# A change to a kernel

A Trainium2 kernel in raw Bass. Each change is traced through the code before it is run; then its result is given, and at the end why.

## The inputs

From the reference program:

~~~python
D_MODEL = 1024
BATCH = 1
SEQ = 1024
DEPTH = 2
N_MIXERS = 3
POOL_WINDOWS = (2, 4, 8, 16)
POOL_GROUPS = len(POOL_WINDOWS)
POOL_GROUP_DIM = D_MODEL // POOL_GROUPS
SGU_CHUNK = 128
SGU_WIDTH = D_MODEL
SGU_HEAD_DIM = 128
SGU_HEADS = SGU_WIDTH // SGU_HEAD_DIM
MLA_HEADS = 16
MLA_Q_LORA = 256
MLA_KV_LORA = 128
MLA_NOPE = 128
MLA_ROPE = 64
MLA_V = 128
ROPE_THETA = 10000.0
Q_BLOCK = 128
D_FF = 4 * D_MODEL
RMS_EPS = 1e-6
LN_EPS = 1e-5
MAX_POS_OFFSET = 4096
N_POOL_LAYERS = len(range(0, DEPTH, N_MIXERS))
N_SGU_LAYERS = len(range(1, DEPTH, N_MIXERS))
N_MLA_LAYERS = len(range(2, DEPTH, N_MIXERS))
DEPTH_2 = 1
GRID_W = 64
HEAD_DIM = 64
D_MIX = D_MODEL
A_HEADS = 8
A_KV_HEADS = 2
B_HEADS = 8
A_WIDTH = A_HEADS * HEAD_DIM
A_KV_WIDTH = A_KV_HEADS * HEAD_DIM
B_WIDTH = B_HEADS * HEAD_DIM
SPLITS = (A_WIDTH, A_KV_WIDTH, A_KV_WIDTH, A_WIDTH, B_WIDTH, B_WIDTH, B_WIDTH, B_WIDTH)
D_IN = sum(SPLITS)
AXIS_DIM = HEAD_DIM // 2
ROPE_PAIRS = AXIS_DIM // 2
def setup_inputs(seed=0):
    out = dict(first_inputs(seed))
    for name, value in second_inputs(seed + 1).items():
        if name != "x":
            out[name + "_2"] = value
    return out
def setup_inputs(seed=0):
    import zlib
    import numpy as np
    out = dict(_drawn_inputs(seed))
    spreads = {}
    factors = {'sgu_ln_g': 4.222,
     'sgu_ln_b': 8.0,
     'sgu_b_s': 2.808,
     'norm_gain_2': 8.0,
     'q_norm_a_2': 8.0,
     'k_norm_a_2': 8.0,
     'na_rpb_2': 35.89,
     'final_norm_gain_2': 7.776}
    for name, (base, spread) in spreads.items():
        noise = np.random.default_rng([zlib.crc32(name.encode()), seed]).standard_normal(out[name].shape)
        drawn = base * np.exp(spread * noise) if base else spread * noise
        out[name] = __import__('jax').numpy.asarray(drawn.astype(out[name].dtype))
    for name, factor in factors.items():
        out[name] = (out[name] * factor).astype(out[name].dtype)
    return out
~~~

## The kernel

This version passes the check below. Parts that the changes do not touch are left out, as marked.

~~~python
import concourse.bass as bass
import numpy as np
from concourse import mybir
F32 = mybir.dt.float32
F32R = mybir.dt.float32r
ALU = mybir.AluOpType
ACT = mybir.ActivationFunctionType
AX_X = mybir.AxisListType.X
P = 128
S = 1024
D = 1024
KT = D // P
NH = 2
H = S // NH
F = 4 * D
UC = 256
UNIT = KT * UC
# ... lines 18 to 21 left out
A_BANKS, D_BANKS = 2, 4
# ... lines 23 to 40 left out
NPASS = len(PASSES)
# ... lines 42 to 44 left out
PRODUCTS = (("S1", "T1", "D", True), ("A11", "B11", "A", True), ("S2", "T2", "B", True), ("S3", "T3", "C", True),
# ... lines 46 to 69 left out
STEPS = ("spatial_load start opening prepare ahead split weights_lo ada mods norm pool up down values normalise_v spatial gates mix "
         "resplit spill project rotation heads v_a silu plain vals attend_start attend attend_end split_x last_unit last "
         "c_again combine first_up first_tile first_sums fetch ops fast fetched_ada loads passes finish").split()
class Tally:
# ... lines 74 to 93 left out
    def loop(self, eng, count, per, body):
        start = dict(self.n)
        with eng.Fori(0, count) as i:
# ... lines 97 to 99 left out
        for name in self.n:
            assert name == "uc" or self.n[name] == start[name] + per.get(name, 0), name
            self.n[name] = start[name] + count * per.get(name, 0)
# ... lines 103 to 177 left out
def reach(eng, sem, count):
    if not isinstance(count, int) or count > 0:
        eng.wait_ge(sem, count)
def build(nc, x_in, cols_in, const_in, c_in, ada_w, ada_t, pool_w, sgu_in, sgu_ws, sgu_bs, sgu_out, w1, w2,
# ... lines 182 to 201 left out
    both = sb("both", [P, 4])
# ... lines 203 to 212 left out
    Whi = sb("Whi", [P, 2, UNIT], F32R)
# ... lines 214 to 302 left out
    PS_ALL = nc.alloc_psum_tensor("banks", [P, 8, H], F32)
    A, Dn, B6, B7 = PS_ALL[:, 0:2, :], PS_ALL[:, 2:6, :], PS_ALL[:, 6, :], PS_ALL[:, 7, :]
    SB_, TP, OB = PS_ALL[:, 0:4, :], PS_ALL[:, 4:6, :], PS_ALL[:, 6:8, :]
# ... lines 306 to 315 left out
    def normed_tile(which, n):
        return X[:, n % KT, half(n // KT)] if which in (1, 3) else NB[:, n % 4, :]
# ... lines 318 to 331 left out
    def operand_at(base, q, t=None):
        if q == 0 and t == NPASS - 1:
            q = 7
        slot, at = (base, q) if q < 4 else (1 - base, q - 4)
        return Whi[:, slot, at * H:(at + 1) * H], Wlo[:, slot, at * H:(at + 1) * H]
# ... lines 337 to 339 left out
        at = {(0, "S1"): 4 * UC, (0, "S2"): 5 * UC, (0, "S4"): 6 * UC, (1, "S1"): 6 * UC}.get((t, name))
# ... lines 341 to 356 left out
        s, at = (T.n["u"] + 2 + n % RAW // 4) % STAGES, n % 4 * H
# ... lines 358 to 369 left out
    def sq_tile(order, i):
        if order == "blocks":
# ... lines 372 to 387 left out
        at = 3 * KT + KH2 + k
# ... lines 389 to 393 left out
    def stats(hf, order="down"):
        if hf == 1 and order in ("pooled", "blocks"):
            return PS_ALL[:, 5 if order == "pooled" else 2, :]
        return (B6, A[:, 1, :])[hf]
    def pair_of(hf, v):
        return stats(hf, "blocks")[:, 0:8].rearrange("p (t v) -> p v t", v=2)[:, v, :]
    def tile(order, i):
        return (i // KT, i % KT) if order == "down" else (i % 4 // 2, 2 * (i // 4) + i % 2)
    def row_of(order, i):
        return 2 * OUT_ORDER[i // 4] + (0, 1, 1, 0)[i % 4] if order == "blocks" else tile(order, i)[1]
    def sums(order, hf):
        if order == "blocks":
# ... lines 406 to 409 left out
    def summed(order):
        return KT - 2 if order in ("pooled", "blocks") else KT - 1
# ... lines 412 to 421 left out
    def last_weights(c):
        if c < 2:
            slot = LAST_SLOT if c == 0 else 1 - LAST_SLOT
            return Whi[:, slot, :], Wlo[:, slot, :]
# ... lines 426 to 447 left out
    std_ready, both_ready, std1_ready = sem("std_ready"), sem("both_ready"), sem("std1_ready")
    x_rescaled = sem("x_rescaled")
    r1_own, r1_ready = sem("r1_own"), sem("r1_ready")
    rstd_own, rstd_ready = sem("rstd_own"), sem("rstd_ready")
# ... lines 452 to 536 left out
    def walk(eng, parts):
        do = {**dict.fromkeys(STEPS, nothing), **parts}
        T = Tally()
# ... lines 540 to 565 left out
        def norm(which, order="down"):
            do["norm"](T, which, order)
            count_norm(which == 4, order)
            T.add(b=16, h=16, g=1)
        def count_norm(dual=False, order="down"):
            T.add(q=2 * KT, s=0 if dual else adds(order, 2 * KT - 1),
                  st=2 * KT if dual else 6 if order in ("pooled", "blocks") else 4, n=2)
        do["start"](T)
        do["opening"](T)
        T.add(q=KT)
        do["pool"](T)
        T.add(u=21, ada=8, mod=4, w=2, c=1, b=16, g=1, d=16)
        T.n["un"] = T.n["u"]
        def mlp(l, after, then):
# ... lines 580 to 640 left out
            for t in range(NPASS):
                do["passes"](T, gate, l, t, base, then)
# ... lines 643 to 648 left out
        T.add(sp=1)
        norm(1, "pooled")
        mlp(0, src_values(0, 0), 2)
        do["spill"](T)
        T.add(sp=1)
        norm(2, "blocks")
# ... lines 655 to 672 left out
        T.add(c=4)
# ... lines 674 to 689 left out
        T.add(h=2 * KT)
        for j in range(4):
            step("project", src_in(sgu_out, j + 1) if j < 3 else src_in(w1[1], 0), dict(d=4),
                 j, mod[:, 1, 2 * KT:3 * KT], j == 0, 3)
        T.add(sp=1)
        norm(3, "project")
        mlp(1, src_in(w_in2, 0), 4)
        do["spill"](T)
        T.add(sp=1)
        norm(4, "blocks")
        ahead = [src_in(w_in2, c) for c in range(1, 13)] + [src_in(w_out2, c) for c in range(4)]
        for T.lead in range(2):
            do["ahead"](T, ahead[T.lead])
        T.lead = 2
# ... lines 704 to 708 left out
        T.add(c=-1)
        do["v_a"](T)
        T.add(a=2, c=1)
        step("silu", nxt(3), dict(a=4), 0)
        stores("vals", 0, P, P)
        T.add(d=8, o=8, ol=8)
# ... lines 715 to 742 left out
        T.add(x=2 * KT, d=16, h=2 * KT)
# ... lines 744 to 746 left out
    def load_head(eng, T, kind, i, e, what, ahead=0):
# ... lines 748 to 773 left out
    with block:
        @block.sync
        def _(sync):
# ... lines 777 to 907 left out
            def passes(T, gate, l, t, base, then):
# ... lines 909 to 938 left out
            def norm(T, which, order):
                if order == "blocks":
                    sync.wait_ge(stat_done, T("st", 2 * KT if which == 4 else 6))
# ... lines 942 to 950 left out
            def project(T, j, gate, first, then=None):
# ... lines 952 to 1040 left out
            walk(sync, dict(start=start, ahead=load, ada=lambda T, l, cc, q: load(T, src_ada(l, cc, q)),
                            split=load, opening=opening, pool=pool, spill=spill, fetch=fetch, first_tile=first_tile, fast=fast, passes=passes,
                            values=values, gates=gates,
                            split_x=split_x, project=project, norm=norm, spatial_load=spatial, c_again=c_again, rotation=rotation, finish=finish,
                            heads=heads, silu=silu, vals=vals, plain=plain, attend_start=attend_start, attend=attend))
        @block.gpsimd
        def _(pool):
# ... lines 1048 to 1059 left out
            def add_squares(T, order, i):
# ... lines 1061 to 1070 left out
                if order == "blocks" and k == 1:
# ... lines 1072 to 1090 left out
            def squares_of(T, j):
                for i in range(4 * j, 4 * j + 4):
                    add_squares(T, "pooled", i)
# ... lines 1094 to 1146 left out
            def passes(T, gate, l, t, base, then):
# ... lines 1148 to 1156 left out
                if then == 2:
                    for i in range(*{NPASS - 2: (0, 4), NPASS - 1: (4, 16)}.get(t, (0, 0))):
                        add_squares(T, "blocks", i)
            def project(T, j, gate, first, then=None):
                for i in range(4 * j, 4 * j + 4):
                    add_squares(T, "project", i)
# ... lines 1163 to 1242 left out
            walk(pool, dict(start=start, pool=pool_step, fast=fast, passes=passes,
                            spatial=spatial, project=project, heads=heads, attend=attend,
                            attend_end=attend_end, last=last))
        @block.scalar
        def _(act):
# ... lines 1248 to 1250 left out
            def split(T, src):
# ... lines 1252 to 1257 left out
                nc.scalar.activation(Whi[:, T.n["w"] % 2, :], stage[:, s, :], ACT.Copy).then_inc(w_hi, 1)
            def square(T, order, i, dual=False, flip=0):
                hf, k = tile(order, i)
                if order == "blocks":
# ... lines 1262 to 1268 left out
                else:
                    last_hf, last_k = tile(order, i - 2)
                    if last_k >= summed(order):
                        act.wait_ge(stat_done, T("st", 3 * last_hf + last_k - 4 if order == "pooled" else 2 * last_hf + 2))
# ... lines 1273 to 1275 left out
            def deviation(T, order, hf, dual=False):
                act.wait_ge(set_ready, 6)
                act.wait_ge(stat_done, T("st", complete(order, hf) if dual else (3 if order in ("pooled", "blocks") else 2) * (hf + 1)))
# ... lines 1279 to 1286 left out
            def norm_hi(T, which, n):
                hf, k = n // KT, n % KT
                shift = 0.0 if which == 4 else mod[:, which // 2, (which % 2) * 3 * KT + k:(which % 2) * 3 * KT + k + 1]
                act.wait_ge(tb_ready, T("b", n + 1))
                nc.scalar.activation(Hhi[:, k, half(hf)], normed_tile(which, n), ACT.Identity, bias=shift).then_inc(hi_done, 1)
            def completed(T, order, i, at, then):
                act.wait_ge(d_free, at)
                square(T, order, i, then == 4, 6 if then == 1 else 0)
            def opening(T):
                act.wait_ge(set_ready, 6)
                nc.scalar.activation(root[:], epsc[:, 0:1], ACT.Sqrt)
                for k in range(KT):
                    act.wait_ge(x_filled[k], 16)
                    nc.scalar.activation(XSQ[:, k, :], X[:, k, :], ACT.Square).then_inc(sq_done, 1)
                for hf in range(NH):
                    act.wait_ge(x_sum, hf + 1)
                    nc.scalar.activation(std1[:, hf, :], stats(hf)[:, 0:4], ACT.Sqrt, scale=1.0 / D,
                                         bias=epsc[:, 0:1]).then_inc(x_std, 1)
                act.wait_ge(c_row_in, 16)
                nc.scalar.activation(acc[:], acc[:], ACT.Silu).then_inc(c_ready, 1)
                nc.scalar.activation(root[:], epsc[:, 0:1], ACT.Sqrt)
                copy_row(0)
                copy_row(1)
            def copy_row(cc):
                act.wait_ge(row_ready, cc + 1)
                act.wait_ge(unit_done, 4 * cc + 4)
                for h in range(2):
                    nc.scalar.activation((rows[0:1, cc, half(h)] if cc < 2 else row2[0:1, 0, half(h)]),
                                         row_bank(cc, h), ACT.Copy).then_inc(row_copied, 1)
            def scaled(n):
                k = pooled_tile(n)
                act.wait_ge(po_ready, n + 1)
                nc.scalar.activation(PG[:, k, :], PO[:, k, :], ACT.Identity, scale=gain[:, 0, k:k + 1],
                                     bias=shift[:, k:k + 1]).then_inc(pooled_g, 1)
            def pool(T):
                act.wait_ge(gain_ready, 1)
                act.wait_ge(x_sum, NH)
                act.wait_ge(shift_ready, 1)
                for n in range(5):
                    scaled(n)
                copy_row(2)
                for n in range(5, KT):
                    scaled(n)
                squares_of(T, 0)
                squares_of(T, 1)
                act.wait_ge(stage_in[20 % STAGES], 16 * (20 // STAGES + 1))
                act.wait_ge(mod_done, 2)
                for h in range(2):
                    at = slice(h * UNIT // 2, (h + 1) * UNIT // 2)
                    nc.scalar.activation(Whi[:, 1, at], stage[:, 20 % STAGES, at], ACT.Copy).then_inc(w_hi, 1)
                squares_of(T, 2)
                squares_of(T, 3)
            def squares_of(T, j):
                for i in range(4 * j, 4 * j + 4):
                    completed(T, "pooled", i, i + 1, 1)
                    if i == 14:
                        deviation(T, "pooled", 0)
# ... lines 1344 to 1350 stand in the diff
                    norm_hi(T, which, n)
            def pass_hi(T, l, t, base, q):
                n = NPASS * l + t
                if q == 0:
                    act.wait_ge(pass_in[t % 2], 16 * (NPASS // 2 * l + t // 2 + 1))
                if PRODUCTS[q][0] in ("S1", "S3", "S2", "S4"):
                    act.wait_ge(ps_sums, 4 * n + ("S1", "S3", "S2", "S4").index(PRODUCTS[q][0]) + 1)
                nc.scalar.activation(pass_columns(t, operand_at(base, q, t)[0]), pass_source(T, t, q), ACT.Copy).then_inc(ps_hi, 1)
            def right_hi(T, l, p, q):
                n = len(SIDES) * p + q
                act.wait_ge(raw_in[n % RAW], 16 * (len(SIDES) * CHUNKS // RAW * l + n // RAW + 1))
                nc.scalar.activation(right_side(SIDES[q], p % KH2)[0], raw_tile(T, n), ACT.Copy).then_inc(raw_hi, 1)
            def passes(T, gate, l, t, base, then):
                o = PASSES[t][0]
                steps = right_steps(t)
                for q in order_of(t):
                    act.wait_ge(pass_done, done_by(l, t, q))
                    if q == 1 and t == FIRST_PASS[o]:
                        if t == 2:
                            act.wait_ge(t_stored["T3"], 16 * PAIRS * (l + 1))
                        nc.scalar.activation(UT[:, o, :], fast_bank("A", t), ACT.Copy).then_inc(u_begun, 1)
                    if t + 1 < NPASS:
                        pass_hi(T, l, t + 1, base, q)
                    if t == 0 and q == 0:
                        for p, r in right_steps(-1)[len(SIDES)]:
                            right_hi(T, l, p, r)
                    for p, r in steps[q]:
                        right_hi(T, l, p, r)
                    if t == NPASS - 1 and q == 3:
                        s = T.n["u"] % STAGES
                        act.wait_ge(stage_in[s], T.fill() * 16)
                        nc.scalar.activation(Whi[:, T.n["w"] % 2, :], stage[:, s, :], ACT.Copy).then_inc(w_hi, 1)
                    if t == NPASS - 1 and q == 0:
                        deviation(T, "blocks", 0, then == 4)
                    for i in SQUARED[then].get((t, q), ()):
                        block_square(T, l, i, then)
                for p, r in steps[len(SIDES)]:
                    right_hi(T, l, p, r)
                if t == NPASS - 1:
                    block_square(T, l, 15, then)
            def block_square(T, l, i, then):
                act.wait_ge(evicted, finished(l, i))
                square(T, "blocks", i, then == 4)
            def project(T, j, gate, first, then=None):
                if j == 0 and then is not None:
                    act.wait_ge(set_ready, 6)
                    nc.scalar.activation(root[:], epsc[:, 0:1], ACT.Sqrt)
                if then is not None:
                    for i in range(4):
                        completed(T, "project", 4 * j + i, T("d", i + 1), then)
# ... lines 1401 to 1640 left out
            walk(act, dict(start=start, prepare=prepare, v_a=v_a, split=split, opening=opening,
                           norm=norm, pool=pool, passes=passes, values=values, gates=gates,
                           combine=combine, first_tile=first_tile, ops=ops, fast=fast,
                           normalise_v=normalise_v, resplit=resplit, project=project, heads=heads,
                           split_x=split_x, last_unit=last_unit, last=last, vals=vals, silu=silu, plain=plain, attend=attend, attend_end=attend_end))
        @block.vector
        def _(dve):
# ... lines 1648 to 1675 left out
            def weights_lo(T, u, w, first, after):
# ... lines 1677 to 1679 left out
                ins = nc.vector.tensor_tensor(Wlo[:, w % 2, at], stage[:, u % STAGES, at],
                                              Whi[:, w % 2, at].bitcast(F32), ALU.subtract)
                if after == 2:
                    ins.then_inc(unit_done, 1)
            def make_gain(T, which):
                if which == 4:
# ... lines 1686 to 1691 left out
                l, sc = which // 2, (which % 2) * 3 * KT + KT
                dve.wait_ge(mod_done, T("mod"))
                nc.vector.scalar_tensor_tensor(out=gain[:, which, :], in0=mod[:, l, sc:sc + KT], scalar=1.0,
                                               in1=col(("mix_g", "mlp_g")[which % 2] + str(l)), op0=ALU.add,
                                               op1=ALU.mult).then_inc(gain_ready, 1)
            def invert(T, hf, dual=False):
                if dual:
                    dve.wait_ge(stat_done, T("st", complete("blocks", hf)))
                    reach(dve, std_ready, T("n", hf))
                    dve.wait_ge(std1_ready, hf + 1)
                    nc.vector.tensor_scalar(out=both[:], in0=pair_of(hf, 0), scalar1=EPS, scalar2=None,
                                            op0=ALU.mult).then_inc(dve_own, 1)
                    own[0] += 1
                    dve.wait_ge(dve_own, own[0])
                    nc.vector.tensor_tensor(both[:], both[:], pair_of(hf, 1), ALU.add) \
                        .then_inc(both_ready, 1)
                dve.wait_ge(std_ready, T("n", hf + 1))
                reach(dve, rstd_ready, T("n", hf))
                nc.vector.reciprocal(rstd[:], std[:]).then_inc(rstd_own, 1)
# ... lines 1711 to 1722 left out
            def normed(n):
                k = pooled_tile(n)
                for hf, bank in enumerate((B7, B6)):
# ... lines 1726 to 1728 left out
                    nc.vector.scalar_tensor_tensor(out=PH[:, n % 2, PAD + hf * H:PAD + (hf + 1) * H],
                                                   in0=X[:, k, half(hf)], scalar=0.5 if k < 2 else 1.0, in1=bank,
# ... lines 1731 to 1737 left out
            def pooled(n):
# ... lines 1739 to 1752 left out
            def first_mods(count, *columns):
                dve.wait_ge(ada_sum, count)
# ... lines 1755 to 1758 left out
            def pool(T):
                for n in range(6):
                    normed(n)
                    pooled(n)
# ... lines 1763 to 1783 left out
                    if q == 2:
                        T.add(mod=2)
                        mods(T, 0, 3)
                        T.add(mod=-2)
                        add_pooled(3)
                T.add(mod=3)
                dve.wait_ge(unit_done, 20)
                mods(T, 0, 4)
                T.add(u=-20, ada=-8, mod=-3)
            def add_pooled(j):
                for i in range(4 * j, 4 * j + 4):
                    hf, k = i % 4 // 2, KT - 2 - 2 * j + i % 2
                    dve.wait_ge(d_ready, i + 1)
                    nc.vector.scalar_tensor_tensor(out=X[:, k, half(hf)], in0=pooled_bank(i),
                                                   scalar=pg[:, k:k + 1], in1=X[:, k, half(hf)],
                                                   op0=ALU.mult, op1=ALU.add).then_inc(d_free, 1)
            def split_lo(T, i, out_lo, out_hi):
                dve.wait_ge(hi_done, T("h", i + 1))
                nc.vector.tensor_tensor(out_lo, TA[:, i % 2, :], out_hi.bitcast(F32),
                                        ALU.subtract).then_inc(lo_done, 1)
            def norm_scaled(T, which, n):
                hf, k = n // KT, n % KT
                if k == 0:
                    dve.wait_ge(rstd_ready, T("n", hf + 1))
                dve.wait_ge(gain_ready, T("g", 1))
                if which in (2, 4):
                    reach(dve, lo_done, T("h", n - 3))
                elif n == 0:
                    dve.wait_ge(x_stored, 16 * KT * T("sp"))
                nc.vector.scalar_tensor_tensor(out=normed_tile(which, n), in0=X[:, k, half(hf)],
                                               scalar=gain[:, which, k:k + 1], in1=(B7, Dn[:, 0, :])[hf],
                                               op0=ALU.mult, op1=ALU.mult).then_inc(tb_ready, 1)
            def norm_lo(T, which, n):
                hf, k = n // KT, n % KT
                shift = 0.0 if which == 4 else mod[:, which // 2, (which % 2) * 3 * KT + k:(which % 2) * 3 * KT + k + 1]
                dve.wait_ge(hi_done, T("h", n + 1))
                nc.vector.scalar_tensor_tensor(out=Hlo[:, k, half(hf)], in0=normed_tile(which, n), scalar=shift,
                                               in1=Hhi[:, k, half(hf)].bitcast(F32), op0=ALU.add,
                                               op1=ALU.subtract).then_inc(lo_done, 1)
            def norm(T, which, order):
                if which in (1, 3):
                    make_gain(T, which)
                    at = 3 * KT
                    nc.vector.tensor_tensor(shift_gap[:], mod[:, which // 2, at + KH2:at + KT], mod[:, which // 2, at:at + KH2],
                                            ALU.subtract).then_inc(gap_ready, 1)
                if order != "blocks":
                    invert(T, 0)
                if order == "pooled":
                    dve.wait_ge(w_hi, 2)
# ... lines 1833 to 1839 stand in the diff
                    if n >= 1:
                        norm_lo(T, which, n - 1)
            def right_sum(T, l, name, k):
                if name == "T1":
                    dve.wait_ge(lo_done, T("h"))
                    a, b = X[:, k, half(1)], X[:, k, half(0)]
                elif name == "T3":
                    dve.wait_ge(tb_ready, T("b", KH2 + k + 1 - KT))
                    dve.wait_ge(sums_lo, 16 * l + k + 1)
                    a, b = X[:, KH2 + k, half(1)], X[:, k, half(1)]
                elif name == "T2":
                    dve.wait_ge(sums_made, 16 * l + k + 1)
                    a, b = X[:, KH2 + k, half(1)], X[:, k, half(0)]
                else:
                    dve.wait_ge(sums_made, 16 * l + 2 * KH2 + k + 1)
                    a, b = X[:, KH2 + k, half(0)], X[:, KH2 + k, half(1)]
                nc.vector.tensor_tensor(sum_place(name, k), a, b, ALU.subtract).then_inc(sums_made, 1)
            def combine(T, l, name):
                for k in range(KH2 if name in SUMS else 0):
                    right_sum(T, l, name, k)
                for k in range(KH2 if name in SUMS else 0):
                    n = 16 * l + KH2 * SUMS.index(name) + k
                    hi, lo = right_side(name, k)
                    dve.wait_ge(sums_hi, n + 1)
                    if name == "T1" and k == 0:
                        dve.wait_ge(gap_ready, l + 1)
                    nc.vector.scalar_tensor_tensor(out=lo, in0=sum_place(name, k), scalar=sum_shift(l, name, k),
                                                   in1=hi.bitcast(F32), op0=ALU.add, op1=ALU.subtract).then_inc(sums_lo, 1)
            def operand_lo(T, g, base, q):
                hi, lo = operand_at(base, q)
                dve.wait_ge(op_hi, 7 * g + q + 1)
                nc.vector.tensor_tensor(columns_of(lo), operand_source(T.n["u"] % STAGES, q), columns_of(hi).bitcast(F32),
                                        ALU.subtract).then_inc(unit_done if q == 6 else op_lo, 1)
            def weight_sum(T, g, name, free):
                s = T.n["u"] % STAGES
                if name == "S1":
                    dve.wait_ge(stage_in[s], T.fill() * 16)
                    if free is not None:
                        dve.wait_ge(unit_done, free)
                    out, a, b, op = columns_of(S_sum[:]), raw_block(s, 1, 0), raw_block(s, 1, 1), ALU.add
                elif name == "S3":
                    out, a, b, op = raw_block(s, 1, 0), raw_block(s, 0, 0), raw_block(s, 1, 0), ALU.subtract
                elif name == "S2":
                    dve.wait_ge(w_sums, 4 * g + 1)
                    dve.wait_ge(op_lo, 6 * g + 1)
                    out, a, b, op = columns_of(S_sum[:]), columns_of(S_sum[:]), raw_block(s, 0, 0), ALU.subtract
                else:
                    dve.wait_ge(w_sums, 4 * g + 3)
                    dve.wait_ge(op_lo, 6 * g + 3)
# ... lines 1889 to 1901 left out
            def join(g, n, out, product, bank, other):
                dve.wait_ge(product_done, 7 * g + product + 1)
                nc.vector.tensor_tensor(out, fast_bank(bank, g), other, ALU.add).then_inc(joined, 1)
# ... lines 1905 to 1954 left out
                join(g, 1, U1[:], 3, "C", U2[:])
                dve.wait_ge(joined, 5 * g + 2)
                join(g, 2, m_full["22"][:], 0, "D", U1[:])
                after(3)
                after(4)
                if p == 0:
                    dve.wait_ge(f_sums, 8 * l + 3)
                    dve.wait_ge(f_stored[0][0], 16 * (2 * l + 2))
                join(g, 3, m_full["21"][:], 5, "C", U2[:])
                after(5)
                if p == 0:
                    dve.wait_ge(f_stored[0][1], 16 * (2 * l + 2))
                join(g, 4, m_full["12"][:], 6, "D", U2[:])
                after(6)
            def evict(l, t, gate, name):
                o, at = PASSES[t][0], {"D1": ("D", 0, "22"), "A1": ("A", 1, None), "B": ("B", 2, None), "C1": ("C", 3, "22"),
                                       "A2": ("A", 4, "11"), "C2": ("C", 5, "21"), "D2": ("D", 6, "12")}
                u = UT[:, o, :]
                if name in at:
                    bank, q, b = at[name]
                    dve.wait_ge(pass_done, done_by(l, t, q))
                    source = fast_bank(bank, t)
                else:
                    source, b = u, name[1:]
                if b is None:
                    if t == FIRST_PASS[o]:
                        dve.wait_ge(u_begun, OUTS * l + t + 1)
                    else:
                        dve.wait_ge(evicted, evicted_by(l, t, name) - 1)
                    nc.vector.tensor_tensor(u, source, u, ALU.add).then_inc(evicted, 1)
                    return
                x, k = out_tile(t, b)
                if t == FIRST_PASS[o] and b in ("22", "11"):
                    dve.wait_ge(x_filled[k], 16 * (l + 2))
                dve.wait_ge(evicted, evicted_by(l, t, name) - 1)
                nc.vector.scalar_tensor_tensor(out=x, in0=source, scalar=gate[:, k:k + 1], in1=x, op0=ALU.mult,
                                               op1=ALU.add).then_inc(evicted, 1)
            def passes(T, gate, l, t, base, then):
                steps = right_steps(t)
                if t == NPASS - 3:
                    make_gain(T, then)
                for q in order_of(t):
                    for of, name in evictions(t, q):
                        evict(l, of, gate, name)
                    if t + 1 < NPASS:
                        pass_lo(T, l, t + 1, base, q)
                    if t == 0 and q == 0:
                        for p, r in right_steps(-1)[len(SIDES)]:
# ... lines 2003 to 2014 stand in the diff
                for n, t in enumerate(tokens):
                    dve.wait_ge(a_free, T("a", n + 1))
                    nc.vector.bn_stats(bstat[:, t, c, :], V[:, t, half(c)]).then_inc(bs_own, 1)
            def offsets():
                dve.wait_ge(ws_loaded, 32)
                dve.wait_ge(row_sum, 1)
                for h in range(KT):
                    bank = (B6, B7)[h // 4]
                    nc.vector.scalar_tensor_tensor(out=bs[:, h, :], in0=bank[:, h % 4 * P:(h % 4 + 1) * P],
                                                   scalar=col("ln_b")[:, h:h + 1], in1=bs[:, h, :],
                                                   op0=ALU.mult, op1=ALU.add).then_inc(bs_ready, 1)
            def normalise_v(T):
                for i in range(KT):
                    dve.wait_ge(bs_own, KT + i + 1)
                    ins = nc.vector.bn_aggr(mv[:, i, :], bstat[:, i].rearrange("p b s -> p (b s)"))
                ins.then_inc(v_norm, 1)
                offsets()
                dve.wait_ge(v_std, 1)
                chained(nc.vector.reciprocal(vrs[:], vstd[:]))
                for i in range(KT):
                    ins = nc.vector.tensor_scalar(out=V[:, i, :], in0=V[:, i, :], scalar1=mv[:, i, 0:1],
                                                  scalar2=vrs[:, i:i + 1], op0=ALU.subtract, op1=ALU.mult)
                ins.then_inc(v_norm, 1)
            def prepare(T, j):
                for h in range(2):
                    dve.wait_ge(hi_done, T("h", 2 * h + 1))
                    nc.vector.tensor_tensor(WSlo[:, h, :], ws[:, 2 * j + h, :], WShi[:, h, :].bitcast(F32),
                                            ALU.subtract).then_inc(lo_done, 1)
                    dve.wait_ge(hi_done, T("h", 2 * h + 2))
                    nc.vector.tensor_tensor(Vlo[:, h], V[:, :, (2 * j + h) * P:(2 * j + h + 1) * P],
                                            Vhi[:, h].bitcast(F32), ALU.subtract).then_inc(lo_done, 1)
            def mix(T, j):
                for h in range(2):
                    head = 2 * j + h
                    for hf in range(NH):
                        i = 2 * h + hf
                        dve.wait_ge(d_ready, T("d", i + 1))
                        dve.wait_ge(a_free, T("a"))
                        dve.wait_ge(bs_ready, KT)
                        bank = Dn[:, i % D_BANKS, :]
                        chained(nc.vector.scalar_tensor_tensor(
                            out=bank.rearrange("p (n t) -> p n t", t=P), in0=bank.rearrange("p (n t) -> p n t", t=P),
                            scalar=col("ln_g")[:, head:head + 1],
                            in1=bs[:, head:head + 1, :].broadcast_to([P, 4, P]), op0=ALU.mult, op1=ALU.add))
                        nc.vector.tensor_tensor(X[:, head, half(hf)], bank, X[:, head, half(hf)],
                                                ALU.mult).then_inc(d_free, 1)
                        if j == 3 and i < 3:
                            for k in (2 * i, 2 * i + 1):
# ... lines 2063 to 2088 left out
            def last(T):
                for i in range(2 * KT):
# ... lines 2091 to 2102 left out
                    if i == 11:
                        invert(T, 0)
# ... lines 2105 to 2107 left out
                invert(T, 1)
                for n in range(KT, 2 * KT):
                    scaled(T, n)
            def scaled(T, n):
# ... lines 2112 to 2114 left out
                nc.vector.scalar_tensor_tensor(out=X[:, k, half(hf)], in0=X[:, k, half(hf)],
                                               scalar=col("final2")[:, k:k + 1], in1=(B7, Dn[:, 0, :])[hf],
                                               op0=ALU.mult, op1=ALU.mult).then_inc(x_scaled, 1)
            def project(T, j, gate, first, then=None):
# ... lines 2119 to 2156 left out
            def head_norm(r):
                if r >= 0:
# ... lines 2159 to 2163 left out
                    nc.vector.scalar_tensor_tensor(out=QN[:, r % 2, :], in0=copies[r % len(copies)][:], scalar=g,
                                                   in1=B6, op0=ALU.mult, op1=ALU.mult).then_inc(qn_done, 1)
            def head_rope(T, r, hf, i):
                if r >= 0:
                    dve.wait_ge(rot_ready, r + 1)
                    chained(nc.vector.tensor_tensor(RT[:, 1, :], B7, rope[:, 1, half(hf)], ALU.mult))
# ... lines 2170 to 2195 left out
            def row_maxima(T, u, kind, n):
# ... lines 2197 to 2200 left out
                else:
# ... lines 2202 to 2209 left out
                    bank = SB_[:, 2 * (u % 2):2 * (u % 2) + n // m, 0:m]
                    nc.vector.memset(top_score[:, u % 2:u % 2 + 1], 0.0)
                    nc.vector.tensor_tensor_reduce(out=scores, in0=bank, in1=bias[u // QT % 2][:, b0:b0 + n].rearrange("p (b n) -> p b n", n=m), scale=-1.0,
# ... lines 2213 to 2264 left out
            walk(dve, dict(start=start, prepare=prepare, ada=ada, fetched_ada=ada, mods=mods, weights_lo=weights_lo,
                           opening=opening, norm=norm, pool=pool, passes=passes, values=values,
                           combine=combine, ops=ops, fast=fast,
                           normalise_v=normalise_v, mix=mix, resplit=resplit, project=project,
# ... lines 2269 to 2272 left out
        def _(pe):
# ... lines 2274 to 2278 left out
            def weights(T, at):
                c = T.n["c"] % 2
                return Whi[:, c, at:at + P], Wlo[:, c, at:at + P]
# ... lines 2282 to 2297 left out
            def both_stats(T, i):
                hf, k = tile("blocks", i)
                pe.wait_ge(sq_done, T("q", i + 1))
                pe.wait_ge(g_sq_ready, 2)
                stat(T, hf, sq_tile("blocks", i), k == 0, k == KT - 1, g_sq[:, row_of("blocks", i), :], "blocks")
            def block_stats(T, hf):
                pe.wait_ge(sum_done, T("s", adds("blocks", 9 + 2 * hf)))
                stat(T, hf, sums("blocks", hf), True, False, order="blocks")
                for i in (12 + 2 * hf, 13 + 2 * hf):
                    pe.wait_ge(sq_done, T("q", i + 1))
                    stat(T, hf, sq_tile("blocks", i), False, i % 2 == 1, order="blocks")
            def spread(T, hf, bank):
                pe.wait_ge(rstd_own, T("n", hf + 1))
                if T.n["n"] == 0:
                    pe.wait_ge(const_loaded, 16)
                along_columns(bank).then_inc(rstd_ready, 1)
            def along_columns(bank, values=rstd):
                for t in range(4):
                    ins = nc.tensor.matmul(bank[:, t * P:(t + 1) * P], values[:, t:t + 1].broadcast_to([P, P]),
                                           con("ident"), start=True, stop=True)
                return ins
            def ada_rows(u):
                cc, q = u // 4, u % 4
                if u == 0:
                    pe.wait_ge(c_ready, 1)
                if u == 8:
                    pe.wait_ge(x_std, 2)
                pe.wait_ge(stage_in[u % STAGES], 16 * (u // STAGES + 1))
                for k in range(2):
                    for h in range(2):
                        ins = nc.tensor.matmul(row_bank(cc, h), c_act[:, 2 * q + k:2 * q + k + 1],
                                               stage[:, u % STAGES, k * D + h * H:k * D + (h + 1) * H],
                                               start=q + k == 0, stop=q + k == 4)
                        if q == 3 and k == 1 and h == 0:
                            ins.then_inc(row_ready, 1)
                ins.then_inc(unit_done, 1)
            def turn_rows(cc):
                pe.wait_ge(row_copied, 2 * cc + 2)
                row = rows[0:1, cc] if cc < 2 else row2[0:1, 0]
                for j in range(KT):
                    ins = nc.tensor.matmul(mod_columns(cc)[:, j:j + 1], row[:, j * P:(j + 1) * P], ones[0:1, 0:1],
                                           start=True, stop=True)
                return ins
            def opening(T):
                for hf in range(NH):
                    pe.wait_ge(x_paired, hf + 1)
                    for t in range(4):
                        at = hf * H + t * P
                        ins = nc.tensor.matmul(stats(hf)[:, t:t + 1], XSQ[:, 0, at:at + P], ones[:, 0:1],
                                               start=t == 0, stop=t == 3)
                    ins.then_inc(x_sum, 1)
                pe.wait_ge(const_loaded, 16)
                for hf, bank in enumerate((B7, B6)):
                    pe.wait_ge(x_rstd, hf + 1)
                    for t in range(4):
                        ins = nc.tensor.matmul(bank[:, t * P:(t + 1) * P], std1[:, hf, t:t + 1].broadcast_to([P, P]),
                                               con("ident"), start=True, stop=True)
                    ins.then_inc(x_spread, 1)
                for u in range(9):
                    ada_rows(u)
# ... lines 2358 to 2363 stand in the diff
                    pooled_seven(T, 1)
                elif order == "blocks":
                    block_stats(T, 1)
                else:
                    first_seven(T, order, 1)
                    eighth(T, order, 1)
                pe.wait_ge(tb_ready, T("b"))
                if order != "blocks":
                    spread(T, 0, B7)
# ... lines 2373 to 2383 stand in the diff
                    hf, d, n = i // 2, i % 2, 4 * j + i
                    reach(pe, d_free, n - 6 if n < 12 else n - 4)
                    if n == 4:
                        pe.wait_ge(tb_ready, 2 * KT)
                    for kk in range(2):
                        pe.wait_ge(pooled_g, 2 * j + kk + 1)
                        w = (2 * g + kk) * 2 * P + d * P
                        ins = nc.tensor.matmul(pooled_bank(n), PW[:, w:w + P], PG[:, 2 * g + kk, half(hf)],
                                               start=kk == 0, stop=kk == 1)
                    ins.then_inc(d_ready, 1)
            def pooled_seven(T, hf):
                pe.wait_ge(sum_done, T("s", adds("pooled", 9 + 2 * hf)))
                if hf == 1:
                    pe.wait_ge(d_free, 2 * KT)
                stat(T, hf, sums("pooled", hf), True, False, order="pooled")
            def pooled_last(T, hf):
                for i in (12 + 2 * hf, 13 + 2 * hf):
                    pe.wait_ge(sq_done, T("q", i + 1))
                    stat(T, hf, SQ[:, i % 2, :], False, i % 2 == 1, order="pooled")
            def pool(T):
                for u in (9, 10, 11):
                    ada_rows(u)
                pe.wait_ge(pool_w_loaded, 16)
                pe.wait_ge(mod_done, 1)
                pool_group(T, 0)
                turn_rows(2).then_inc(ada_sum, 1)
                pool_group(T, 1)
                pool_group(T, 2)
                pool_group(T, 3)
                pooled_seven(T, 0)
                pooled_last(T, 0)
            def gates(T, j):
                up(T)
            def up(T):
                pe.wait_ge(unit_done, T("uc"))
                for hf in range(NH):
                    for f in range(FT):
                        reach(pe, a_free, T("a", hf * FT + f - A_BANKS + 1))
                        for k in range(KT):
                            tile_of_up(T, up_bank(hf * FT + f), hf, f, k)
            def tile_of_up(T, bank, hf, f, k):
                ins = product(bank, weights(T, k * UC + f * P),
                              (Hhi[:, k, half(hf)], Hlo[:, k, half(hf)]), k == 0, k == KT - 1)
                if k == KT - 1:
                    ins.then_inc(a_ready, 1)
            def first_up(T, l, unit):
                pe.wait_ge(unit_done, T("uc"))
                if unit == 0:
# ... lines 2432 to 2448 left out
            def fast(T, l, p, base, unit, last):
                g = T.n["f"]
                for q, (_, side, bank, first) in enumerate(PRODUCTS):
# ... lines 2452 to 2471 left out
                    for k in range(KH2):
                        at = slice(k * P, (k + 1) * P)
                        ins = product(fast_bank(bank, g), (hi[:, at], lo[:, at]), right_side(side, k),
                                      first and k == 0, k == KH2 - 1, not first)
                    ins.then_inc(product_done, 1)
            def passes(T, gate, l, t, base, then):
                n = NPASS * l + t
                o, p0, p1 = PASSES[t]
                for q in order_of(t):
                    _, side, bank, first = PRODUCTS[q]
# ... lines 2482 to 2513 left out
                    for p in range(p0, p1):
                        at = slice((p - p0) * P, (p - p0 + 1) * P)
                        ins = product(fast_bank(bank, t), (hi[:, at], lo[:, at]), right_side(side, p % KH2),
                                      first and p == p0, p == p1 - 1, not first)
                    ins.then_inc(pass_done, 1)
                    if t == NPASS - 1 and q == 6:
                        spread(T, 0, B7)
                    if t == NPASS - 1 and then == 4 and q != 1:
                        for i in SQUARED[then].get((t, LAST_ORDER[LAST_ORDER.index(q) - 1]), ()):
                            both_stats(T, i)
                    if t == NPASS - 1 and then == 2 and q == 0:
                        block_stats(T, 0)
            def spatial(T):
                pe.wait_ge(ws_masked, KT)
                pe.wait_ge(a_free, T("a", -8))
                for g, bank in enumerate((B6, B7)):
                    ins = nc.tensor.matmul(bank, ones[:], ws[:, 4 * g:4 * g + 4, :], start=True, stop=True)
# ... lines 2531 to 2548 left out
            def value_part(T, c, kh, tokens, slot, k_first=False):
                ks = range(4 * kh, 4 * kh + 4)
                for t, k in [(t, k) for k in ks for t in tokens] if k_first else [(t, k) for t in tokens for k in ks]:
# ... lines 2552 to 2560 left out
                    bank, tok, w = value_bank(c, t), slice(t * P, (t + 1) * P), slice(k % 4 * H, (k % 4 + 1) * H)
                    nc.tensor.matmul(bank, Hhi[:, k, tok], Whi[:, slot, w], start=k == 0, stop=False)
                    nc.tensor.matmul(bank, Hhi[:, k, tok], Wlo[:, slot, w], start=False, stop=False)
                    ins = nc.tensor.matmul(bank, Hlo[:, k, tok], Whi[:, slot, w], start=False, stop=k == KT - 1)
# ... lines 2565 to 2576 left out
            def project(T, j, gate, first, then=None):
                pe.wait_ge(unit_done, T("uc"))
                for i in range(4):
# ... lines 2580 to 2587 left out
                    if then is not None and 4 * j + i == 14:
                        reach(pe, std_ready, T("n"))
                        pe.wait_ge(bs_ready, KT)
                        first_seven(T, "project", 0)
                    if then is not None and 4 * j + i == 15:
                        eighth(T, "project", 0)
# ... lines 2594 to 2604 left out
            def last(T):
                for i in range(2 * KT):
# ... lines 2607 to 2621 left out
                    if i == 12:
                        spread(T, 0, B7)
# ... lines 2624 to 2671 left out
            def head_spread(r):
                if r >= 0:
                    pe.wait_ge(hx_done, r + 1)
                    reach(pe, qn_done, r)
                    for t in range(4):
                        ins = nc.tensor.matmul(B6[:, t * P:(t + 1) * P], HX[:, t, :], con("ident"),
                                               start=True, stop=True)
                    ins.then_inc(hs_ready, 1)
            def rotate(r):
                if r >= 0:
                    pe.wait_ge(qn_done, r + 1)
                    reach(pe, rf_done, r)
                    nc.tensor.matmul(B7, con("rot"), QN[:, r % 2, :], start=True, stop=True).then_inc(rot_ready, 1)
            def plain(T, what, head):
                project(T, 0, None, False)
# ... lines 2687 to 2716 left out
            def vals(T, head, at, n):
                pe.wait_ge(unit_done, T("uc"))
                c = T.n["c"] % 2
                for i in range(QT):
                    reach(pe, d_free, T("d", i - D_BANKS + 1))
                    tok, bank = slice(i * P, (i + 1) * P), Dn[:, i % D_BANKS, 0:n]
                    for k in range(KT):
                        w = slice(k * UC + at, k * UC + at + n)
                        nc.tensor.matmul(bank, Hhi[:, k, tok], Whi[:, c, w], start=k == 0, stop=False)
                        nc.tensor.matmul(bank, Hhi[:, k, tok], Wlo[:, c, w], start=False, stop=False)
                        ins = nc.tensor.matmul(bank, Hlo[:, k, tok], Whi[:, c, w], start=False, stop=k == KT - 1)
                    ins.then_inc(d_ready, 1)
            def scores(T, u, kind, n, before):
# ... lines 2730 to 2738 left out
                for at in range(0, n, m):
                    bank = SB_[:, 2 * (u % 2) + at // m, 0:m]
                    q = QS[:, e, qt * P:(qt + 1) * P]
                    nc.tensor.matmul(bank, q, KH[:, e, k0 + at:k0 + at + m], start=True, stop=False)
                    ins = nc.tensor.matmul(bank, q, KL[:, e, k0 + at:k0 + at + m], start=False, stop=True)
# ... lines 2744 to 2788 left out
            walk(pe, dict(start=start, v_a=v_a, opening=opening, norm=norm,
                          pool=pool, passes=passes, spatial=spatial, values=values, gates=gates, mix=mix,
                          first_up=first_up, fast=fast,
                          project=project, last=last, heads=heads, vals=vals,
# ... lines 2793 to 2824 left out
    both = np.concatenate([full.reshape(P, -1), inner.reshape(P, -1)], axis=1)
# ... lines 2826 to 2861 left out
~~~

## The check

Each version is built for the chip and then run in the instruction-level simulator with its race detector on. The run must end, and the outputs must be finite and agree with the reference within bounds. A version can fail by a data race, a semaphore race, a deadlock, NaN or inf, wrong values, a read of memory that it has not written, or a refusal by the build. The simulator fills memory that was never written with NaN and refuses most reads of bytes that still belong to an earlier tile.

## Change 1, to the kernel above

~~~diff
--- before.py
+++ after.py
@@ -1344,7 +1344,7 @@
             def norm(T, which, order):
                 if order == "project":
                     deviation(T, order, 0)
-                at = 4 if order == "pooled" else 2 if which == 4 else 0
+                at = 4 if order == "pooled" else 2 if order == "blocks" else 0
                 for n in range(2 * KT):
                     if n == at:
                         deviation(T, order, 1, which == 4)
@@ -1833,7 +1833,7 @@
                     nc.vector.tensor_tensor(Wlo[:, 1, :], stage[:, 20 % STAGES, :], Whi[:, 1, :].bitcast(F32),
                                             ALU.subtract).then_inc(unit_done, 1)
                 for n in range(2 * KT + 1):
-                    if n == (6 if order == "pooled" else 2):
+                    if n == (6 if order == "pooled" else 0 if order == "project" else 2):
                         invert(T, 1, which == 4)
                     if n < 2 * KT:
                         norm_scaled(T, which, n)
@@ -2003,12 +2003,11 @@
                             right_lower(T, l, p, r)
                     for p, r in steps[q]:
                         right_lower(T, l, p, r)
-                    if t == NPASS - 1 and q == 4:
+                    if t == NPASS - 1 and q == 0:
+                        invert(T, 0, then == 4)
                         dve.wait_ge(w_hi, T("w", 1))
                         nc.vector.tensor_tensor(Wlo[:, T.n["w"] % 2, :], stage[:, T.n["u"] % STAGES, :],
                                                 Whi[:, T.n["w"] % 2, :].bitcast(F32), ALU.subtract).then_inc(unit_done, 1)
-                    if t == NPASS - 1 and q == 0:
-                        invert(T, 0, then == 4)
                 for p, r in steps[len(SIDES)]:
                     right_lower(T, l, p, r)
             def values(T, c, tokens):
@@ -2358,6 +2357,8 @@
                 turn_rows(0)
                 turn_rows(1).then_inc(ada_sum, 1)
             def norm(T, which, order):
+                if order == "project":
+                    stay_busy(T, 5, B7)
                 if which == 4:
                     both_stats(T, 15)
                 elif order == "pooled":
@@ -2373,11 +2374,11 @@
                 if which != 4 and order != "pooled":
                     spread(T, 1, Dn[:, 0, :])
                 stay_busy(T, 4 if which == 4 else 7)
-            def stay_busy(T, count):
+            def stay_busy(T, count, bank=B6):
                 pe.wait_ge(w_hi, T("w"))
                 c = T.n["c"] % 2
                 for _ in range(count):
-                    nc.tensor.matmul(B6, Whi[:, c, 0:P], Whi[:, c, 0:H], start=True, stop=True)
+                    nc.tensor.matmul(bank, Whi[:, c, 0:P], Whi[:, c, 0:H], start=True, stop=True)
             def pool_group(T, j):
                 g = 3 - j
                 for i in range(4):
~~~

### Trace

1. The hunks, in order.
 (a) ACT `norm`: `at` becomes 2 for every `"blocks"` norm, so norm 2 moves from 0 to 2; it touches `std`, `std_ready`, `Hhi`, `hi_done`.
 (b) DVE `norm`: for `"project"` (norm 3) `invert(T, 1)` moves from n=2 to n=0; `rstd`, `rstd_own`, Dn bank 0.
 (c) DVE `passes`: the `Wlo` subtraction in the last pass moves from q==4 to q==0, behind `invert(T, 0, ...)`; `Wlo`, `stage`, `unit_done`.
 (d) PE `norm`: five matmuls into B7 at the start of the project norm.
 (e) `stay_busy` gains `bank=B6`.

2. (a), norm 2. DVE trips: n=0 `norm_scaled(0)`; n=1 `norm_scaled(1)`, then `norm_lo(0)` waits `hi_done` h+1; n=2 `invert(T,1)` waits `std_ready` n+2. ACT trips: `norm_hi(0)` waits `tb_ready` b+1, `norm_hi(1)` waits b+2, then `deviation(1)`. Is there a cycle? Both tb increments come before the DVE blocks at n=2, and `hi_done` h+1 needs only tb b+1. `deviation(1)` waits `stat_done` st+6, from PE `block_stats(T, 1)`, which waits on `sum_done` and `sq_done`. Those squares belong to `passes`, ahead of this norm. There is no cycle.

3. Does the earlier `norm_hi(0)` overwrite `Hhi` while PE still reads it? It follows tb b+1, which follows `rstd_ready` n+1, from `spread(T, 0, B7)` after product q==6 of the last pass. The order of the last pass is left out, but the printed lines constrain it. `block_stats(T, 0)` after q==0 needs squares 12 and 13, and `operand_at` moves q 0 out of the base slot. That fits 0 and 6 standing last. Norm 4 already made this early write behind the same spread. Where squares and sums of `"blocks"` lie is left out; nothing printed puts them in `Hhi`.

4. Does PE overwrite Dn bank 0 while it holds the statistics of half 1? `stats(1,"blocks")` is `PS_ALL[:, 2, :]`, the same bank that `spread(T, 1, Dn[:, 0, :])` writes. `spread` waits `rstd_own` n+2; that reciprocal waits `std_ready` n+2, which follows ACT's read. The bank is therefore read before it is replaced. The bias `mod` reaches ACT through `gain_ready` and tb.

5. (b), norm 3. DVE now runs `invert(0)`, `invert(1)`, then `norm_scaled(0)`. `invert(1)` waits std n+2 and `rstd_ready` n+1. ACT runs `deviation(0)`, then `deviation(1)` at n=0, before any `norm_hi`. PE runs statistics for half 1, then `pe.wait_ge(tb_ready, T("b"))`, where b holds only earlier norms because `T.add(b=16...)` follows the step; then spread 0, then spread 1. Nothing there waits for a tile of this norm. The reciprocal's overwrite of `rstd` is held by `reach(dve, rstd_ready, T("n", hf))`. Some lines of `deviation` are left out; a wait there on the first reciprocal would be met, since `invert(0)` is still first.

6. Spread 1 may now run earlier into Dn bank 0, which project tiles used. Are they evicted? `completed` waits `d_free` i+1 before each square, and PE's statistics need the squares; `stat_done` 4, `std_ready` and `rstd_own` follow. Every eviction precedes the spread.

7. (c). Is `w_hi` T("w",1) reachable at q==0? ACT increments it at q==3, having waited only for its own earlier work. Reuse of the base slot requires products 1, 2, 3 finished there, and step 3 puts q==0 late. Could `invert(0)` need the delayed `unit_done`? Its chain is `std_ready`, `stat_done`, `sum_done`/`sq_done`, `evicted`; none printed waits for `unit_done`. Evictions at q==0 are issued above both. PE's and sync's lines for the pass are partly left out, so a wait there on this count cannot be excluded. `stage` stays held until the subtraction increments `unit_done`, and `Wlo`'s old contents were consumed before `w_hi`.

8. (d)(e). Who last reads B7? `offsets` reads B6 and B7 on DVE and increments `bs_ready`; PE waits `bs_ready, KT` at tile 14 of project, before this norm. The statistics of project use B6 and A bank 1, so ACT's read of B6 for half 0 meets no write in B7. `spread(T, 0, B7)` later starts afresh with start=True; the Trainium skill's tensor engine page says matmuls complete in program order, so the junk lands first. DVE reads B7 only after `rstd_ready`.

9. The weights: `w_hi` T("w") and `c` are the same at the norm's start and its end, where the existing call reads the same slot. ACT's splits counted by T("w") precede its norm, so the earlier wait cannot hang on it. Output is 512 fp32 columns, one bank; operands stay F32R in SBUF. No new name lacks a writer.

10. Nothing found fails. The riskiest new access is the PE write into B7 at the start of the project norm, closed by `pe.wait_ge(bs_ready, KT)`. The remaining doubt is the unseen pass order and waits around `unit_done`. A pass is forecast.

Verdict before the run: it passes the check (chance of passing: 86 in 100).

### Result

The version passed the check.

## Why change 1 passed

A near version failed with a data race:

~~~text
PsumBankConflict: PSUM bank conflict (core 0): Activation READ(banks) and the earlier PE WRITE(banks) both use PSUM bank 6, partitions 0-31, and nothing orders them: the earlier instruction is PE instruction #4272 and engine Activation is only synchronized with PE instructions through #4269.
Prior Instruction I-19649 :  PE Matmult out=[dt.float32@banks_set+3072:[[4096, 128], [1, 512]]] in=[dt.float32r@Whi_67_set+2048:[[4096, 128], [1, 512]], dt.float32r@Whi_67_set+2048:[[4096, 128], [1, 128]]] start_tensor_calc=True stop_tensor_calc=True tile_size=(128, 128) tile_position=(0, 0) 
[cut]
~~~

From that version to this one:

~~~diff
--- before.py
+++ after.py
@@ -2358,6 +2358,6 @@
                 turn_rows(1).then_inc(ada_sum, 1)
             def norm(T, which, order):
-                if which in (2, 3):
-                    stay_busy(T, 5)
+                if order == "project":
+                    stay_busy(T, 5, B7)
                 if which == 4:
                     both_stats(T, 15)
@@ -2375,9 +2375,9 @@
                     spread(T, 1, Dn[:, 0, :])
                 stay_busy(T, 4 if which == 4 else 7)
-            def stay_busy(T, count):
+            def stay_busy(T, count, bank=B6):
                 pe.wait_ge(w_hi, T("w"))
                 c = T.n["c"] % 2
                 for _ in range(count):
-                    nc.tensor.matmul(B6, Whi[:, c, 0:P], Whi[:, c, 0:H], start=True, stop=True)
+                    nc.tensor.matmul(bank, Whi[:, c, 0:P], Whi[:, c, 0:H], start=True, stop=True)
             def pool_group(T, j):
                 g = 3 - j
~~~

The easiest place to break was the bank chosen for the five added matmuls at the start of PE `norm` when `order == "project"`. Half 0's statistics are in B6: `stats` returns `(B6, A[:, 1, :])[hf]`, and `first_seven(T, "project", 0)` and `eighth(T, "project", 0)` fill it near the end of `project`. ACT reads them in `deviation(T, order, 0)`, and nothing printed before the extra matmuls makes PE wait for that read.

The near version ran `stay_busy(T, 5)` into B6 for `which in (2, 3)`. The message names an Activation READ and a PE WRITE in bank 6, with ACT synchronized only through #4269 while the write is #4272. The output offset 3072 is 6 × 512, and both inputs are `Whi`, so it is a `stay_busy` matmul. The message does not say which norm; likely norm 3, since in norm 2 a `spread` that waits `rstd_own` appears to come first.

This version writes B7, and only for "project". B7's earlier readers in `offsets` are closed by `pe.wait_ge(bs_ready, KT)` at tile 14. Its next write, `spread(T, 0, B7)`, follows on the same engine, and DVE reads after `rstd_ready`. The deciding rule, in the message and the Trainium skill's PSUM page, is that two engines' accesses to one bank and quadrant must be ordered.

On a chip. No chip run of this version is shown, and a pass in the simulator leaves that open.

The trace in hindsight. The forecast was right. Step 8 decided it: it set ACT's read of half 0 in B6 against the new write in B7, and closed B7's old readers with `bs_ready`.

Step 7 has one false phrase: ACT increments `w_hi` at q==3 "having waited only for its own earlier work". The code there first waits `pass_done` and `stage_in[s]`, which PE products and a load must meet.

Steps 3 and 7 rested on the left-out pass order, step 7 also on left-out PE and sync lines, and step 5 on left-out lines of `deviation`. The pass settles, in the simulator only, the doubts about `unit_done` and the moved `Wlo` subtraction.

To carry over. When filler matmuls are added to keep TensorE busy, find what the target PSUM bank still holds, and which wait on PE follows the other engine's last read of it.
